# A change to a kernel

A Trainium2 kernel in raw Bass. Each change is traced through the code before it is run; then its result is given, and at the end why.

## The inputs

From the reference program:

~~~python
D_MODEL = 1024
BATCH = 1
SEQ = 512
DEPTH = 2
DEC_BATCH = 1
DEC_SEQ = 32
PAST_LEN = 256
CHUNK = 64
Q_BLOCK = 128
N_MEM = 256
MEM_HEADS = 4
MEM_HEAD = D_MODEL // MEM_HEADS
MEM_SCALE = MEM_HEAD ** -0.5
RG_WIDTH = D_MODEL // 4
RG_BLOCKS = 4
RG_BLOCK = RG_WIDTH // RG_BLOCKS
CONV_W = 4
LRU_C = 8.0
RW_HEADS = 4
RW_HEAD = 64
RW_WIDTH = RW_HEADS * RW_HEAD
RW_DECAY_LORA = 32
RW_A_LORA = 32
RW_G_LORA = 64
RW_IN = 3 * RW_WIDTH + RW_DECAY_LORA + RW_A_LORA + RW_G_LORA
RW_SPLITS = [RW_WIDTH, 2 * RW_WIDTH, 3 * RW_WIDTH, 3 * RW_WIDTH + RW_DECAY_LORA,
             3 * RW_WIDTH + RW_DECAY_LORA + RW_A_LORA]
GN_EPS = 64e-5
L2_EPS = 1e-12
MLA_HEADS = 8
QK_NOPE = 64
QK_ROPE = 32
V_HEAD = 64
Q_LORA = 256
KV_LORA = 128
MLA_IN = Q_LORA + KV_LORA + QK_ROPE
MLA_WIDTH = MLA_HEADS * V_HEAD
MLA_SCALE = (QK_NOPE + QK_ROPE) ** -0.5
ROPE_BASE = 10000.0
MIX_IN = 2 * RG_WIDTH + RW_IN + MLA_IN
MIX_SPLITS = [RG_WIDTH, 2 * RG_WIDTH, 2 * RG_WIDTH + RW_IN]
EPS = 1e-6
~~~

The reference program's inputs, by name, type and shape:

~~~text
x_prompt: float32 [1, 512, 1024]
x_sample: float32 [1, 32, 1024]
state_rg_conv: float32 [2, 1, 3, 256]
state_rg_h: float32 [2, 1, 256]
state_rw_shift: float32 [2, 1, 896]
state_rw_wkv: float32 [2, 1, 4, 64, 64]
cache_mla_ckv: float32 [2, 1, 256, 128]
cache_mla_krope: float32 [2, 1, 256, 32]
cache_mem_k: float32 [2, 1, 256, 4, 256]
cache_mem_v: float32 [2, 1, 256, 4, 256]
mem_prompt: float32 [1, 256, 1024]
norm_mix: float32 [2, 1024]
w_in: float32 [2, 1024, 1824]
rg_conv_w: float32 [2, 4, 256]
rg_conv_b: float32 [2, 256]
rg_wa: float32 [2, 4, 64, 64]
rg_ba: float32 [2, 256]
rg_wx: float32 [2, 4, 64, 64]
rg_bx: float32 [2, 256]
rg_lambda: float32 [2, 256]
rw_mu: float32 [2, 896]
rw_w0: float32 [2, 256]
rw_w2: float32 [2, 32, 256]
rw_a0: float32 [2, 256]
rw_a2: float32 [2, 32, 256]
rw_g2: float32 [2, 64, 256]
rw_k_k: float32 [2, 256]
rw_k_a: float32 [2, 256]
rw_r_k: float32 [2, 4, 64]
rw_gn_w: float32 [2, 256]
rw_gn_b: float32 [2, 256]
mla_q_norm: float32 [2, 256]
mla_kv_norm: float32 [2, 128]
mla_w_uq: float32 [2, 256, 8, 96]
mla_w_uk: float32 [2, 128, 8, 64]
mla_w_uv: float32 [2, 128, 8, 64]
w_out: float32 [2, 1024, 1024]
norm_mem: float32 [2, 1024]
norm_mem_kv: float32 [2, 1024]
mem_w_q: float32 [2, 1024, 4, 256]
mem_w_k: float32 [2, 1024, 4, 256]
mem_w_v: float32 [2, 1024, 4, 256]
mem_w_o: float32 [2, 4, 256, 1024]
norm_ffn: float32 [2, 1024]
ffn_w1: float32 [2, 1024, 4096]
ffn_w2: float32 [2, 4096, 1024]
norm_final: float32 [1024]
~~~

## The kernel

This version passes the check below. Parts that the changes do not touch are left out, as marked.

~~~python
import numpy as np
import concourse.bass as bass
from concourse import mybir
from contextlib import ExitStack
DEPTH, SEQ, DEC, PAST, D = 2, 512, 32, 256, 1024
T = SEQ + DEC
HALF_T = T // 2
KT = D // 128
MEM, MHEADS = 256, 4
RG_COLS, CONV = 2, 4
RGW = (CONV - 1) + SEQ + (CONV - 1) + DEC
XCW = RGW - (CONV - 1)
XH = XCW // 2 + 1
RWT = 7
RWW = 1 + SEQ + 1 + DEC
CH = 64
GRP = 128
NG = SEQ // GRP + 1
FR = SEQ + CH
NCH = FR // CH
HEADS, NOPE, ROPE = 8, 64, 32
QKD = NOPE + ROPE
BLOCKS = SEQ // 128
MKD = QKD + BLOCKS
KEYS = T + PAST
# ... lines 26 to 56 left out
IN = ["x6", "g0", "g1", "x2", "x3", "x0", "x1", "gate0", "gate1", "cq0", "cq1", "ckv", "x4", "x5", "kr"]
N_IN = len(IN)
# ... lines 59 to 73 left out
UNIT_LIST = DENSE + FFN
NU = len(UNIT_LIST)
# ... lines 76 to 88 left out
HALVES = 6
def _placed():
# ... lines 91 to 100 stand in the diff
        parity.append(normal % 2 if wide else None)
        normal += wide
    return half, freed, parity
HALF, FREED, PARITY = _placed()
BEFORE = [max((m for m in range(n) if PARITY[m] == PARITY[n]), default=None) for n in range(DEPTH * NU)]
# ... lines 106 to 117 left out
OUTS = [("y_out", (128, 8, T)), ("last_out", (DEPTH, 128, 30)), ("wkv_out", (DEPTH, 128, 2, 2, 64)),
        ("ckv_out", (DEPTH, 128, T)), ("kr_out", (DEPTH, ROPE, T)),
        ("memk_out", (DEPTH, 128, 8, MEM)), ("memv_out", (DEPTH, 128, 2, D))]
UNITS = [(h, b) for h in range(HEADS) for b in range(5)]
NORM_PARTS = [(0, 2 * GRP), (2 * GRP, T)]
# ... lines 123 to 129 stand in the diff
    if _u > 1 and UNITS[_u - 2][0] % 2:
        USES.append(("w", _u - 2))
    if _h + 1 < HEADS and _b < (2 if _h % 2 == 0 else 4):
        USES.append(("p", 4 * (_h + 1) + _b))
# ... lines 134 to 157 left out
def _rec_steps():
# ... lines 159 to 169 left out
    slots = [("factor", 0, i) for i in range(FACTOR_STEPS)] + first
    for pair in zip(*lanes):
        slots += pair
    return slots + lanes[1][-3:], FACTOR_STEPS + alone
# ... lines 174 to 180 stand in the diff
    for i in range(ALONE):
        order += "r" + (BESIDE_FACTORS[i] if i < FACTOR_STEPS else "a" * (1 + i % 2))
# ... lines 183 to 188 left out
PER_LAYER = {
# ... lines 190 to 193 left out
    "frames_zeroed": 1, "rows_kept": 2,
    "rg_conv": 1, "rg_z": 4, "rg_a": 2, "rg_scan": 1, "rg_gates": 1, "rg_gelu_in": 1, "rg_gelu": 1, "rg_ix": 1, "rg_ln": 1, "rg_q": 1,
# ... lines 196 to 202 stand in the diff
    "state_mm": NCH, "state_out": NCH, "y_out": NCH,
    "gn_sum": 4, "gn_mean": 2, "gn_sq": 2, "gn_var": 1, "gn_ln": 1, "gn_rstd": 2, "g_out": 2, "gn_gated": 2, "rw_y": 2,
    "lat_sq": 1, "lat_sum": 1, "lat_rstd": 1, "cq_n": 1, "ckv_n": 1, "kr_ready": 1,
    "cq_hi": 2, "cq_lo": 1, "uq_hi": HEADS, "uq_lo": HEADS, "marks": 1,
    "v_mm": 7, "v_out": 7, "q_mm": 2 * HEADS, "q_read": 2 * HEADS, "q_sum": 2 * HEADS, "q_hi": 2 * HEADS,
# ... lines 208 to 212 left out
def build(nc, wall, lw_d, vec_d, cst_d, x_d, mem_d, mks_d, mvs_d, outs):
# ... lines 214 to 218 left out
    with ctx:
        base = nc.sbuf_base + -nc.sbuf_base % 32
        def place(name, col, shape, dtype):
            return nc.alloc_sbuf_tensor_at(name, shape, dtype, offset=base + 4 * col)
        def sem(name):
            return ctx.enter_context(nc.semaphore(name))
        ARENA = 53216
        col = {}
        def carve(at, limit, **shapes):
            got = []
            for name, shape in shapes.items():
                col[name] = at
                got.append(place(name, at, (128,) + shape, F32)[(slice(None),) * (len(shape) + 1)])
                at += int(np.prod(shape))
                at += -at % 8
            assert at - 7 <= limit, (at, limit)
            col["end"] = at
            return got
# ... lines 237 to 239 left out
        FIX = col["end"]
# ... lines 241 to 244 left out
        MIX = FIX + 8 * T + HALVES * 1024
        xs, kk, cq, ckv, kr, rg, gate, raw, ell, bneg, aq, ak, aP, aPT = carve(
            MIX, ARENA, xs=(RWT, FR), kk=(2, FR), cq=(2, T), ckv=(T,), kr=(T,), rg=(2, RGW), gate=(2, T),
# ... lines 248 to 253 left out
        akH = place("akH", col["ak"], [128, 2, KEYS], F32R)
# ... lines 255 to 258 left out
        k_others, = carve(col["rg"] + 792, col["gate"] + 64, k_others=(KEYS - SEQ,))
        av, = carve(col["raw"] - 1024, col["ell"] - 2 * T, av=(7, 512))
        bonus, = carve(col["ell"] - 2 * T, col["ell"], bonus=(2, T))
        ra, rix, ru, e1, et = carve(col["aq"], ARENA - 1096, ra=(2, XCW), rix=(2, XCW), ru=(2, XCW), e1=(2, T),
                                    et=(T,))
# ... lines 264 to 274 stand in the diff
        ctx1 += carve(col["kk"], col["cq"], BK1=(2, 256))
        decay = ctx1.pop(5)
        LG, MG, XX, P, TK, BK = ([a, b] for a, b in zip(ctx0, ctx1))
        yrw = hT[:, 2:4, :]
        mem32, = carve(MIX, ARENA, mem32=(8, MEM))
# ... lines 280 to 282 left out
        oT, mq, mks, mvs, mkp, mvp, mP, mPT, sq = carve(
            MIX, ARENA, oT=(8, T), mq=(8, T), mks=(8, MEM), mvs=(2, D), mkp=(8, MEM), mvp=(2, D), mP=(3, 256),
# ... lines 285 to 299 left out
        def C(name, a, b, rows=slice(0, 128)):
            return cst[rows, CST[name] + a:CST[name] + b]
        def V(l, name, i=0):
            return vec[:, l, VEC[name] + i:VEC[name] + i + 1]
        def W(name, a, b, rows=slice(0, 128)):
            return lw[rows, LW[name] + a:LW[name] + b]
# ... lines 306 to 313 left out
        rope, swap, chunk_rows = slice(64, 96), slice(96, 128), slice(QKD, MKD)
# ... lines 315 to 319 left out
        def bank(i, a=0, b=512):
            return PS[:, i * 512 + a:i * 512 + b]
# ... lines 322 to 336 left out
        vstep, astep, setup_abs, setup_exp, setup_vec = (
            sem(n) for n in ("vstep", "astep", "setup_abs", "setup_exp", "setup_vec"))
        s = {n: sem(n) for n in PER_LAYER}
        before = dict(sq_ready=8, sq_added=7, rms_sum=1, rms_rstd=1)
        def at(l, name, i=1):
            return before.get(name, 0) + l * PER_LAYER[name] + i
# ... lines 343 to 379 left out
        def wait_tile(e, l, st, i):
            e.wait_ge(pe_done, tile_no(l, st, i) + 1)
        def wait_evac(e, l, st, i):
            eng, v = evac_value(l, UNIT[(st, i)])
# ... lines 384 to 390 stand in the diff
            if h % 2:
                return W("wa", 0, n) if b % 2 else odd_turned[:, 0:n]
            if b == 3:
                return W("uv", 0, n)
            at_ = (0, 128, 384, 0, 768)[b]
# ... lines 396 to 403 left out
        def values(j):
            return av[:, (j + 2) % 7, :]
        def wait_bank(e, l, use):
            same = [u for u in USES[:USES.index(use)] if bank_of(u) == bank_of(use)]
            if not same:
                return
            kind, n = same[-1]
            if kind == "v":
                e.wait_ge(s["v_out"], at(l, "v_out", n + 1))
            elif kind == "s":
                e.wait_ge(s["a_exp"], at(l, "a_exp", n + 1))
            elif kind == "w":
                e.wait_ge(s["a_o"], at(l, "a_o", weighed_no(n)))
            elif kind == "g":
                name = ("gn_mean", "gn_var", "gn_gated")[n]
                e.wait_ge(s[name], at(l, name))
            elif n % 4 < 2:
                e.wait_ge(s["q_read"], at(l, "q_read", 2 * (n // 4) + n % 4 + 1))
            else:
                e.wait_ge(s["k_out"], at(l, "k_out", 2 * (n // 4) + n % 4 - 1))
                e.wait_ge(s["k_kept"], at(l, "k_kept", n // 4 + n % 4 - 1))
# ... lines 425 to 454 left out
        def nth(kind, g, b=0):
            mine = [step for step in REC_STEPS if step[0] == kind]
# ... lines 457 to 498 left out
        def _(e):
# ... lines 500 to 536 left out
            for l in range(DEPTH):
# ... lines 538 to 561 left out
                for j in range(2):
                    e.tensor_copy(aqH[chunk_rows, j, :], C("cos", 0, T, chunk_rows))
                    ins = e.tensor_copy(akH[chunk_rows, j, 0:SEQ], C("maskk", 0, SEQ, chunk_rows))
# ... lines 565 to 601 left out
        def _(e):
            def mm(out, a, b, start=True, stop=True):
                return e.matmul(out, lhsT=a, rhs=b, start=start, stop=stop)
# ... lines 605 to 792 left out
            for l in range(DEPTH):
# ... lines 794 to 796 left out
                def tokens(g):
# ... lines 798 to 910 left out
                def state(g, c):
# ... lines 912 to 915 left out
                    src = pair(W("S0", 0, 128)) if n == NCH - 1 else S[:, n % 2, :, :]
# ... lines 917 to 924 left out
                def keep_busy(n):
                    for _ in range(n):
                        mm(bank(7), ident, C("reset", 0, 512))
# ... lines 928 to 975 left out
                def project(n):
                    h, p = n // 4, n % 4
                    wait_bank(e, l, ("p", n))
                    o = bank(bank_of(("p", n)))
                    a, b = PIECES[p]
                    if p < 2:
                        e.wait_ge(s["uq_lo"], at(l, "uq_lo", h + 1))
                        for k in range(2):
                            last = three(mm, o[:, 0:b - a], [uqH(l, h)[:, k, :], uq(lwL, h)[:, k, :]],
                                         [cqH(l, k)[:, a:b], cqL[:, k, a:b]], k == 0, k == 1)
                        last.then_inc(s["q_mm"], 1)
                    elif p == 2:
                        mm(o, W("uk", 64 * h, 64 * h + 128), ckv[:, 0:SEQ]).then_inc(s["k_mm"], 1)
                    else:
                        mm(o[:, 0:DEC], W("uk", 64 * h, 64 * h + 128), ckv[:, SEQ:T])
                        mm(o[:, DEC:DEC + PAST], W("uk", 64 * h, 64 * h + 128),
                           W("ckv", 0, PAST)).then_inc(s["k_mm"], 1)
                def score(u):
# ... lines 994 to 1009 left out
                    mm(o, aqL[0:QKD, j, q], akH[0:QKD, j, keys], False, True).then_inc(s["a_score"], 1)
# ... lines 1011 to 1026 left out
                def weigh(u):
# ... lines 1028 to 1036 left out
                    else:
                        for j in range(3):
                            for i, m in heads:
                                r = slice(0, 128) if j else slice(0, DEC)
                                last = mm(weighed(DEC)[rows_of[i % 2], :], values(4 + j)[r, 64 * i:64 * i + 64],
# ... lines 1042 to 1052 stand in the diff
                        score(u)
                        if u >= 2 and UNITS[u - 2][0] % 2:
                            weigh(u - 2)
                        yield
# ... lines 1057 to 1062 left out
                        yield
                    turn(len(UNITS) - 1)
                    weigh(len(UNITS) - 2)
                    yield
                    weigh(len(UNITS) - 1)
# ... lines 1068 to 1082 stand in the diff
                norm_squares(1)
                out_begun(l)
# ... lines 1085 to 1147 left out
        def _(e):
            steps = 0
            def act(out, in_, f, **kw):
                return e.activation(out, in_, f, **kw)
            def link(ins):
                nonlocal steps
                steps += 1
                ins.then_inc(astep, 1)
                e.wait_ge(astep, steps)
# ... lines 1157 to 1200 left out
            for l in range(DEPTH):
                def uq_hi(h):
# ... lines 1203 to 1207 left out
                    act(uqH(l, h), uq(lw, h), ACT.Copy).then_inc(s["uq_hi"], 1)
                for i in range(N_IN):
# ... lines 1210 to 1214 left out
                    elif i == 2:
                        e.wait_ge(s["low_ready"], at(l, "low_ready"))
                        act(xs[0:32, 6, 0:T], xs[0:32, 6, 0:T], ACT.Tanh)
                        act(xs[64:128, 6, 0:T], xs[64:128, 6, 0:T], ACT.Tanh, scale=0.5).then_inc(s["low_tanh"], 1)
# ... lines 1219 to 1245 left out
                    elif i == 7:
# ... lines 1247 to 1252 left out
                        act(ru, ru, ACT.Ln, scale=2.0, bias=K(C_TINY)).then_inc(s["rg_ln"], 1)
                        act(e1, e1, ACT.Exp, scale=-0.5).then_inc(s["kk_rstd"], 1)
                    elif i == 8:
                        e.wait_ge(s["rg_q"], at(l, "rg_q"))
                        act(ru, ru, ACT.Exp, scale=0.5).then_inc(s["rg_sq"], 1)
                    elif i == 11:
                        e.wait_ge(s["rg_gelu_in"], at(l, "rg_gelu_in"))
                        act(gx, gx, ACT.Tanh, scale=GELU_C).then_inc(s["rg_gelu"], 1)
                    elif i == 12:
                        wait_evac(e, l, "in", IN.index("ckv"))
                        act(lat_sq[:, 0:2, :], cq, ACT.Square)
                        act(lat_sq[:, 2, :], ckv, ACT.Square).then_inc(s["lat_sq"], 1)
                    elif i == 13:
                        e.wait_ge(s["lat_sum"], at(l, "lat_sum"))
                        act(lat_r[:, 0, :], Q(2), ACT.Ln, scale=1.0 / 256, bias=K(C_EPS))
                        link(act(lat_r[:, 1, :], Q(3), ACT.Ln, scale=1.0 / 128, bias=K(C_EPS)))
                        act(lat_r, lat_r, ACT.Exp, scale=-0.5).then_inc(s["lat_rstd"], 1)
# ... lines 1270 to 1283 stand in the diff
                    act(TK[x][r, 0:2, :], pair(bank(2 * x))[r], ACT.Copy)
                    act(BK[x][r], pair(bank(2 * x + 1))[r], ACT.Copy).then_inc(s["tok_out"], 1)
                def merged_out(g, b):
# ... lines 1287 to 1291 left out
                    else:
# ... lines 1293 to 1297 left out
                        act(TK[x][r, 2, :], bank(2 * x, 256, 512)[r, :], ACT.Copy).then_inc(s["mv_out"], 1)
                def solved_out(g):
                    x, r = lane_of(g), live(g)
                    e.wait_ge(s["solve"], at(l, "solve", nth("solve", g)))
# ... lines 1302 to 1310 stand in the diff
                        elif kind == "solve":
                            solved_out(g)
                        yield
                def norm_early(i):
# ... lines 1315 to 1317 left out
                    elif i == 2:
                        e.wait_ge(s["gn_var"], at(l, "gn_var"))
                        link(act(rstd_early, rstd_early, ACT.Ln, scale=1.0 / 64, bias=K(C_GN)))
                        act(rstd_early, rstd_early, ACT.Exp, scale=-0.5).then_inc(s["gn_rstd"], 1)
                def sums_kept():
                    e.wait_ge(s["gn_sum"], at(l, "gn_sum", 2))
                    act(rstd_early, norm_sums(l, 0), ACT.Copy).then_inc(s["gn_var"], 1)
                def group_norm():
                    e.wait_ge(s["y_out"], at(l, "y_out", NCH))
# ... lines 1327 to 1338 left out
                    act(norm_rstd(1), norm_sums(l, 1), ACT.Ln, scale=1.0 / 64, bias=K(C_GN)).then_inc(s["gn_ln"], 1)
                    e.wait_ge(s["gn_ln"], at(l, "gn_ln"))
                    act(norm_rstd(1), norm_rstd(1), ACT.Exp, scale=-0.5).then_inc(s["gn_rstd"], 1)
# ... lines 1342 to 1344 left out
                def queries_hi(n):
                    h, p = n // 4, n % 4
                    e.wait_ge(s["q_sum"], at(l, "q_sum", 2 * h + p + 1))
                    a, b = PIECES[p]
                    act(aqH[0:QKD, h % 2, a:b], hT[0:QKD, h % 2, a:b], ACT.Copy).then_inc(s["q_hi"], 1)
                def keys_hi(n):
                    h, p = n // 4, n % 4
                    if h >= 2:
                        e.wait_ge(s["a_score"], at(l, "a_score", 5 * (h - 1)))
                    a, b = PIECES[p]
                    if h % 2:
                        e.wait_ge(s["k_kept"], at(l, "k_kept", h - 1 + p - 1))
                        act(akH[0:64, 1, a:b], keys_kept(h - 1, p), ACT.Copy).then_inc(s["k_hi"], 1)
                        return
                    e.wait_ge(s["k_mm"], at(l, "k_mm", h + p - 1))
                    o = bank(bank_of(("p", n)), 0, b - a)
                    act(akH[0:64, 0, a:b], o[0:64, :], ACT.Copy).then_inc(s["k_hi"], 1)
                    if h:
                        e.wait_ge(s["k_out"], at(l, "k_out", 2 * h))
                    act(keys_kept(h, p), o[64:128, :], ACT.Copy).then_inc(s["k_kept"], 1)
                def turned_out(u):
# ... lines 1366 to 1369 left out
                    else:
                        act(turned(u)[0:DEC, 0:DEC], bank(6, 0, DEC)[0:DEC, :], ACT.Copy)
                        last = act(pair(turned(u)[:, DEC:3 * DEC]), pair(bank(6, 128, 384))[:, :, 0:DEC], ACT.Copy)
                    last.then_inc(s["a_T_out"], 1)
                def head_out(u):
                    h, b = UNITS[u]
                    n = 128 if b < 4 else DEC
# ... lines 1377 to 1385 stand in the diff
                            head_out(u - 2)
                        e.wait_ge(s["a_max"], at(l, "a_max", u + 1))
                        act(aP[0:n, u % 2, 0:nk], bank(bank_of(("s", u)), 0, nk)[0:n, :], ACT.Exp, scale=MLA_SCALE,
# ... lines 1389 to 1405 left out
                        yield
                    turned_out(len(UNITS) - 1)
                    head_out(len(UNITS) - 2)
# ... lines 1409 to 1423 stand in the diff
                for i in range(8):
                    ahead(l, "out", i)
# ... lines 1426 to 1428 left out
                    if l == 0 and i == 4:
                        e.wait_ge(mem_sum, 1)
                        link(act(mrs, bank(6, 0, MEM), ACT.Ln, scale=1.0 / D, bias=K(C_EPS)))
                        act(mrs, mrs, ACT.Exp, scale=-0.5).then_inc(mem_rstd, 1)
                    if i == 5:
                        e.wait_ge(s["mem_scaled"], at(l, "mem_scaled"))
                        act(memH[:, :, :], mem32, ACT.Copy).then_inc(s["mem_hi"], 1)
                    wait_evac(e, l, "out", i)
                    square(3 * l + 1, i)
                for st in ("mk", "mv"):
                    for i in range(8):
# ... lines 1440 to 1449 left out
                        if st == "mk":
                            act(mkp[:, i, :], bank(2 * PARITY[tile_no(l, st, i)], 0, 256),
                                ACT.Copy).then_inc(evac["act"], 1)
                        else:
                            o = values_bank(l, i) * 512
                            act(mvp[:, :, 128 * i - 128:128 * i + 128], pair(PS[:, o:o + 1024])[:, :, 0:256],
                                ACT.Copy).then_inc(evac["act"], 1)
# ... lines 1457 to 1469 left out
                def attention_mem():
                    for kind, n in MEM_STEPS:
# ... lines 1472 to 1477 left out
                        elif kind == "turn":
# ... lines 1479 to 1481 left out
                            act(mPT[:, h % 2, :, 128 * b:128 * b + m], pair(bank(6, 0, 256))[:, :, 0:m],
                                ACT.Copy).then_inc(s["m_T_out"], 1)
                        elif kind == "weigh":
                            a, b = ((0, SEQ), (SEQ, T))[n % 2]
                            e.wait_ge(s["m_pv"], at(l, "m_pv", n + 1))
                            act(oT[:, n // 2, a:b], bank(mem_bank(n), 0, b - a), ACT.Copy).then_inc(s["m_o"], 1)
# ... lines 1488 to 1555 left out
        def _(e):
            steps = 0
            def link(ins):
                nonlocal steps
                steps += 1
                ins.then_inc(vstep, 1)
                e.wait_ge(vstep, steps)
# ... lines 1563 to 1580 left out
            def mixed_lo(l, h_from, src, k, j):
                e.wait_ge(s["h_hi"], at(l, "h_hi", h_from + j + 1))
                tt(hL[:, k, :], src[:, k, :], plain(hH[:, k, :]), ALU.subtract).then_inc(s["h_ready"], 1)
# ... lines 1584 to 1586 left out
            def residual(l, st, i):
# ... lines 1588 to 1591 left out
                tt(xT[:, k, :], ps, xT[:, k, :], ALU.add).then_inc(evac["dve"], 1)
# ... lines 1593 to 1603 left out
            for k in range(1, 8):
# ... lines 1605 to 1607 left out
                tt(sq[:, 0, :], sq[:, 0, :], oT[:, k, :], ALU.add).then_inc(s["sq_added"], 1)
# ... lines 1609 to 1622 left out
            for l in range(DEPTH):
# ... lines 1624 to 1629 left out
                def uq_lo(h):
                    e.wait_ge(s["uq_hi"], at(l, "uq_hi", h + 1))
                    tt(uq(lwL, h), uq(lw, h), plain(uqH(l, h)), ALU.subtract).then_inc(s["uq_lo"], 1)
                for i, name in enumerate(IN):
# ... lines 1634 to 1638 left out
                    elif i == 14:
                        for k in range(2):
# ... lines 1641 to 1646 stand in the diff
                        tt(raw[:, t, 1:1 + SEQ], ps[:, 0:SEQ], rs[:, 0:SEQ], ALU.mult)
                        tt(raw[:, t, 2 + SEQ:RWW], ps[:, SEQ:T], rs[:, SEQ:T], ALU.mult).then_inc(evac["dve"], 1)
                        wait_evac(e, l, "in", i)
                        tt(xs[:, t, 0:SEQ], raw[:, t, 0:SEQ], raw[:, t, 1:1 + SEQ], ALU.subtract)
                        link(tt(xs[:, t, SEQ:T], raw[:, t, 1 + SEQ:RWW - 1], raw[:, t, 2 + SEQ:RWW], ALU.subtract))
                        stt(xs[:, t, 0:SEQ], xs[:, t, 0:SEQ], V(l, "mu", t), raw[:, t, 1:1 + SEQ], ALU.mult, ALU.add)
                        ins = stt(xs[:, t, SEQ:T], xs[:, t, SEQ:T], V(l, "mu", t), raw[:, t, 2 + SEQ:RWW],
                                  ALU.mult, ALU.add)
                        if t == 6:
                            ins.then_inc(s["low_ready"], 1)
                        else:
                            link(ins)
                        if t in (2, 3):
                            ins = ts(kk[:, t - 2, 0:T], xs[:, t, 0:T], V(l, "k_k", t - 2), None, ALU.mult)
                            if t == 3:
                                ins.then_inc(s["kk_raw"], 1)
                    elif name[:2] == "cq":
                        tt(cq[:, t, :], ps, rs, ALU.mult).then_inc(evac["dve"], 1)
                    elif name == "ckv":
                        tt(ckv, ps, rs, ALU.mult).then_inc(evac["dve"], 1)
                    elif name == "kr":
                        tt(kr[rope, :], ps[rope, :], C("cos", 0, T, rope), ALU.mult)
                        tt(aq[rope, 0, :], ps[swap, :], C("sin", 0, T, swap), ALU.mult).then_inc(evac["dve"], 1)
                        wait_evac(e, l, "in", i)
                        link(tt(kr[rope, :], kr[rope, :], aq[rope, 0, :], ALU.add))
                        tt(kr[rope, :], kr[rope, :], rs[rope, :], ALU.mult).then_inc(s["kr_ready"], 1)
                    elif name[0:2] == "ga":
                        tt(gate[:, t, :], ps, rs, ALU.mult).then_inc(evac["dve"], 1)
                    else:
# ... lines 1676 to 1680 left out
                        for j in range(1, CONV):
                            ins = stt(xc[:, t, :], rg[:, t, j:j + XCW], V(l, "conv_w", 2 * j + t), xc[:, t, :],
# ... lines 1683 to 1685 left out
                        if t:
                            ins.then_inc(s["rg_conv"], 1)
# ... lines 1688 to 1694 left out
                    elif i == 6:
                        e.wait_ge(s["rg_gates"], at(l, "rg_gates"))
                        stt(rix, rix, 1.0, xc, ALU.add, ALU.mult).then_inc(s["rg_ix"], 1)
                    elif i == 7:
                        e.wait_ge(s["rg_ln"], at(l, "rg_ln"))
                        tt(ru, ru, xc, ALU.subtract).then_inc(s["rg_q"], 1)
# ... lines 1701 to 1709 left out
                    elif i == 9:
                        for t in range(2):
                            e.tensor_tensor_scan(rh[:, t, 0:SEQ], ra[:, t, 0:SEQ], rix[:, t, 0:SEQ], 0.0, ALU.mult,
                                                 ALU.add)
                            ins = e.tensor_tensor_scan(rh[:, t, SEQ:T], ra[:, t, SEQ + 3:XCW], rix[:, t, SEQ + 3:XCW],
                                                       V(l, "h0", t), ALU.mult, ALU.add)
                        ins.then_inc(s["rg_scan"], 1)
# ... lines 1717 to 1721 left out
                    elif i == 11:
                        e.wait_ge(s["rg_gelu"], at(l, "rg_gelu"))
                        link(stt(gate, gx, 1.0, gate, ALU.add, ALU.mult))
                        e.wait_ge(s["rows_kept"], at(l, "rows_kept", 1))
                        stt(rgo, gate, 0.5, rh, ALU.mult, ALU.mult).then_inc(s["rg_done"], 1)
                    elif i == 12:
                        for t in range(2):
# ... lines 1729 to 1734 stand in the diff
                            ins = stt(cq[:, t, :], cq[:, t, :], V(l, "q_norm", t), lat_r[:, 0, :], ALU.mult, ALU.mult)
                        ins.then_inc(s["cq_n"], 1)
                    elif i == 13:
                        e.wait_ge(s["rows_kept"], at(l, "rows_kept", 2))
                        for t in range(2):
# ... lines 1740 to 1756 stand in the diff
                        tt(be, bneg, ke, ALU.mult)
                        tt(ke, xs[:, 2:4, :], ke, ALU.mult)
                        tt(afr[:, 0, :, :], kk, afr[:, 0, :, :], ALU.mult)
                        return
                    tt(kf, xs[:, 2:4, :], bf, ALU.mult)
                    tt(bf, bneg, bf, ALU.mult)
                    tt(afr[:, 1, :, :], xs[:, 0:2, :], afr[:, 1, :, :], ALU.mult).then_inc(s["factors"], 1)
                def score_l_out(g):
# ... lines 1765 to 1769 left out
                    tt(pair(P[x].rearrange("p a n -> p (a n)"))[q], two_banks(x, 256, 384, q),
                       bc(C("lev", 0, 128, q), 2), ALU.mult).then_inc(s["score_l_out"], 1)
                def score_m_out(g):
                    x, r = lane_of(g), live(g)
                    e.wait_ge(s["score_m"], at(l, "score_m", nth("score_m", g)))
                    tt(pair(MG[x].rearrange("p a n -> p (a n)"))[r], two_banks(x, 0, 256, r),
                       bc(C("mask2", 0, 256, r), 2), ALU.mult).then_inc(s["score_m_out"], 1)
# ... lines 1777 to 1788 left out
                def blocks_out(g):
# ... lines 1790 to 1794 left out
                    for c in chunks_of(g):
                        ins = tt(rp[:, c, :, :], pair(bank(2 * x + c, 256, 384)), afr[:, 1, :, frames(g, c)], ALU.add)
                    ins.then_inc(s["blocks_out"], 1)
                def states_out(g, c):
                    x, n = lane_of(g), 2 * g + c
                    e.wait_ge(s["state_mm"], at(l, "state_mm", nth("state", g, c)))
                    m = min(CH, T - CH * n)
                    e.tensor_copy(S[:, 2 if n == NCH - 1 else (n + 1) % 2, :, :], pair(bank(2 * x + c, 128, 256))).then_inc(s["state_out"], 1)
                    e.tensor_copy(yrw[:, :, CH * n:CH * n + m], pair(bank(2 * x + c, 384, 512))[:, :, 0:m])\
                        .then_inc(s["y_out"], 1)
# ... lines 1805 to 1812 stand in the diff
                            score_m_out(g)
                        elif kind == "cross":
# ... lines 1815 to 1822 left out
                def norm_mean(i):
                    y = yrw[:, :, slice(*NORM_PARTS[i])]
                    e.wait_ge(s["gn_sum"], at(l, "gn_sum", 2 * i + 1))
                    stt(y, norm_sums(l, i), -1.0 / 64, y, ALU.mult, ALU.add).then_inc(s["gn_mean"], 1)
                def norm_gated(i):
# ... lines 1828 to 1830 left out
                    for t in range(2):
                        gated = norm_sums(l, i, True)[:, t, :]
                        stt(yrw[:, t, cols], yrw[:, t, cols], V(l, "gn_w", t), gated, ALU.mult, ALU.mult)
                        ins = stt(bonus[:, t, cols], bonus[:, t, cols], V(l, "gn_b", t), gated, ALU.add, ALU.mult)
                    ins.then_inc(s["gn_gated"], 1)
                    e.wait_ge(s["gn_gated"], at(l, "gn_gated", i + 1))
                def norm_end(i):
# ... lines 1838 to 1840 left out
                    tt(y, y, bonus[:, :, slice(*NORM_PARTS[i])], ALU.add).then_inc(s["rw_y"], 1)
# ... lines 1842 to 1853 left out
                def queries_out(n):
# ... lines 1855 to 1862 left out
                    tt(rs[rope, a:b], ps[swap, :], C("sin", a, b, swap), ALU.mult).then_inc(s["q_read"], 1)
                    e.wait_ge(s["q_read"], at(l, "q_read", i))
                    tt(q[rope, :], q[rope, :], rs[rope, a:b], ALU.add).then_inc(s["q_sum"], 1)
                def queries_lo(n):
                    h, p = n // 4, n % 4
                    e.wait_ge(s["q_hi"], at(l, "q_hi", 2 * h + p + 1))
                    a, b = PIECES[p]
                    tt(aqL[0:QKD, h % 2, a:b], hT[0:QKD, h % 2, a:b], plain(aqH[0:QKD, h % 2, a:b]),
                       ALU.subtract).then_inc(s["q_out"], 1)
                def rotary_keys_lo(j):
                    tt(akL(l, j)[rope, 0:T], kr[rope, :], plain(akH[rope, j, 0:T]), ALU.subtract)
                    tt(akL(l, j)[rope, T:KEYS], W("kr", 0, PAST, rope), plain(akH[rope, j, T:KEYS]), ALU.subtract)
                def keys_lo(n):
                    h, p = n // 4, n % 4
                    e.wait_ge(s["k_hi"], at(l, "k_hi", 2 * h + p - 1))
                    a, b = PIECES[p]
                    if h % 2:
                        e.wait_ge(s["k_kept"], at(l, "k_kept", h - 1 + p - 1))
                        whole = keys_kept(h - 1, p)
                    else:
                        whole = bank(bank_of(("p", n)), 0, b - a)[0:64, :]
                    tt(akL(l, h % 2)[0:64, a:b], whole, plain(akH[0:64, h % 2, a:b]),
                       ALU.subtract).then_inc(s["k_out"], 1)
# ... lines 1886 to 1890 left out
                def normalise(u, name, p, n, nk):
                    e.wait_ge(s[name + "_exp"], at(l, name + "_exp", u + 1))
                    r = stat[0:n, 22 + u % 2:23 + u % 2]
                    link(e.reciprocal(r, stat[0:n, 20 + u % 2:21 + u % 2]))
                    m = p[0:n, u % 2, 0:nk]
                    ts(m, m, r, None, ALU.mult).then_inc(s[name + "_norm"], 1)
# ... lines 1897 to 1917 stand in the diff
                            norm_mean(0)
                        elif u == NORM_UNITS[2]:
# ... lines 1920 to 1938 left out
                for i in range(8):
                    ahead(l, "out", i)
                    if i == 4:
                        e.wait_ge(mem_rstd, 1)
                        e.wait_ge(tokens_ld, 16 * (l + 1))
                        for k in range(8):
                            ins = stt(mem32[:, k, :], mem32[:, k, :], V(l, "g_memkv", k), mrs, ALU.mult, ALU.mult)
                        ins.then_inc(s["mem_scaled"], 1)
                    if i == 6:
                        e.wait_ge(s["mem_hi"], at(l, "mem_hi"))
                        tt(memL[:, :, :], mem32, plain(memH[:, :, :]), ALU.subtract).then_inc(s["memn"], 1)
# ... lines 1950 to 2068 left out
def _constants(norm_final):
# ... lines 2070 to 2074 left out
    row, col = i[:, None], i[None, :]
# ... lines 2076 to 2101 left out
def kernel(**inputs):
# ... lines 2103 to 2110 left out
    for name, src in _VECTORS.items():
# ... lines 2112 to 2116 left out
    def put(name, at, m, r=slice(0, 128)):
        lw[:, r, LW[name] + at:LW[name] + at + m.shape[-1]] = m
    for name, src in (("wa", "rg_wa"), ("wx", "rg_wx")):
# ... lines 2120 to 2138 left out
    place = {"x": rw0, "cq": mla0, "ckv": mla0 + 256, "g": 0, "gate": 256}
# ... lines 2140 to 2170 left out
    ins = [nc.dram_tensor(k, v.shape, F32, kind="ExternalInput").ap() for k, v in arrays.items()]
# ... lines 2172 to 2184 left out
    ckv = o["ckv_out"].transpose(0, 2, 1)[:, None]
    kr = o["kr_out"].transpose(0, 2, 1)[:, None]
# ... lines 2187 to 2191 left out
~~~

## The check

Each version is built for the chip and then run in the instruction-level simulator with its race detector on. The run must end, and the outputs must be finite and agree with the reference within bounds. A version can fail by a data race, a semaphore race, a deadlock, NaN or inf, wrong values, a read of memory that it has not written, or a refusal by the build. The simulator fills memory that was never written with NaN and refuses most reads of bytes that still belong to an earlier tile. The race detector takes semaphore waits and drains, with what follows from them, as order. Queue order serves between TensorE's matmuls and transposes, except in the row-tile case below; on another engine it does not order a compute instruction's write after an earlier compute instruction's read, whatever the distance. It also counts as data races, when nothing orders them, two engines on one PSUM bank and 32-partition quadrant, reads included; two matmuls from different row tiles of one tiling mode into one bank and quadrant; and two Pool instructions in which different Q7 cores both read or both write the same 16 partitions, the cores being counted from each operand's start partition. A wait on an engine's compute instruction covers its earlier compute instructions. Most reads of SBUF or PSUM bytes last written under another tensor's name are refused, padding included.

## Change 1, to the kernel above

~~~diff
--- before.py
+++ after.py
@@ -91,10 +91,10 @@
     half, freed, parity, owner, at_, normal = [], [], [], [-1] * HALVES, 0, 0
     for n in range(DEPTH * NU):
         wide = UNIT_LIST[n % NU][0] != "f1"
-        at_ += wide and at_ % 2
+        at_ += -at_ % HALVES if n % NU == 0 else wide and at_ % 2
         mine = [at_ % HALVES] + [at_ % HALVES + 1] * wide
         half.append(mine[0])
-        freed.append(max(owner[h] for h in mine))
+        freed.append(max([owner[h] for h in mine] + freed[-1:]))
         for h in mine:
             owner[h] = n
         at_ += len(mine)
@@ -123,7 +123,7 @@
 NORM_UNITS = (34, 36, 37)
 OUT_ROWS = (0, 1, 4, 5, 6, 7, 2, 3)
 PIECES = [(0, T // 2), (T // 2, T), (0, SEQ), (SEQ, KEYS)]
-USES = [("v", j) for j in range(7)] + [("p", p) for p in (2, 3, 0, 1)]
+USES = [("p", 0), ("p", 1), ("v", 0), ("p", 2), ("p", 3)] + [("v", j) for j in range(1, 7)]
 FIRST = len(USES)
 for _u, (_h, _b) in enumerate(UNITS):
     USES.append(("s", _u))
@@ -174,7 +174,7 @@
 FACTOR_STEPS = 5
 REC_STEPS, ALONE = _rec_steps()
 ATT_STEPS = 2 + 2 * len(UNITS) + 1
-KEEP_BUSY = {0: 3, 2: 2, 3: 1, 4: 2}
+KEEP_BUSY = {2: 2, 3: 1, 4: 2}
 BESIDE_FACTORS = ("", "aaa", "aaa", "a", "a")
 def _turns():
     order = ""
@@ -196,7 +196,7 @@
     "rg_sq": 1, "rg_done": 1,
     "low_ready": 1, "low_tanh": 1, "low_z": 4, "low_gate": 4, "kk_raw": 1, "kk_sq": 1, "kk_sum": 2,
     "kk_rstd": 1, "rk_ready": 1, "rk_sum": 2, "bonus": 2,
-    "decay_cum": 1, "decay_exp": 1, "factors": 1,
+    "decay_cum": 2, "decay_exp": 1, "factors": 1,
     "tok_T": NG, "tok_out": NG, "score_l": NG, "score_l_out": NG, "score_m": NG, "score_m_out": NG,
     "cross": CROSSES, "cross_out": CROSSES, "merge": CROSSES + NG, "merge_out": CROSSES + NG,
     "mv": NG, "mv_out": NG, "solve": NG, "solve_out": NG, "blocks": NG, "blocks_out": NG,
@@ -264,11 +264,21 @@
         gx, lat_sq, lat_r, e2 = carve(col["aq"], ARENA - 1096, gx=(2, T), lat_sq=(3, T), lat_r=(2, T), e2=(2, T))
         xc, = carve(ARENA - 1096, ARENA, xc=(2, XCW))
         rh = rgo = xc[:, :, 0:T]
-        afr, bf, kf, be, ke = carve(FIX, MIX, afr=(2, 2, FR), bf=(2, FR), kf=(2, FR), be=(2, FR), ke=(2, FR))
+        afr, bf, be = carve(FIX, MIX, afr=(2, 2, FR), bf=(2, FR), be=(2, FR))
+        SIDE = HALVES * 512
+        KF = [col["end"], FIX + 8 * T + SIDE + 448]
+        kf = place("kf", KF[0], [128, 2, KF[1] - KF[0]], F32)[:, :, 0:FR]
+        P0, = carve(KF[0] + FR, MIX, P=(4, CH))
+        KE = [col["end"], KF[1] + FR]
+        ke = place("ke", KE[0], [128, 2, KE[1] - KE[0]], F32)[:, :, 0:FR]
+        assert KF[0] >= FIX + 8 * T and KF[0] + FR <= FIX + 8 * T + 1024 <= KE[0] and KE[0] + FR <= FIX + 8 * T + 2048
+        assert KF[1] + FR <= FIX + 8 * T + SIDE + 1024 <= KE[1] and KE[1] + FR <= FIX + 8 * T + SIDE + 2048
+        assert all(HALF[l * NU + 12 + i] == 2 * i for l in range(DEPTH) for i in range(3))
+        TK0, BK0, LG0 = carve(KE[0] + FR, KF[1], TK=(3, 256), BK=(2, 256), LG=(4, 128))
+        MG0, XX0, S = carve(KE[1] + FR, MIX, MG=(4, 128), XX=(2, 4, CH), S=(3, 2, CH))
+        ctx0 = [LG0, MG0, XX0, P0, TK0, BK0]
         Lc, le = kf, ke
         one = dict(LG=(4, 128), MG=(4, 128), XX=(2, 4, CH), P=(4, CH))
-        ctx0 = carve(col["end"], MIX, **one, TK=(3, 256), BK=(2, 256))
-        S, = carve(col["end"], MIX, S=(3, 2, CH))
         ctx1 = carve(col["ell"], col["aq"], **{n + "1": v for n, v in one.items()})
         rstd_early, = carve(col["end"], col["aq"], rstd_early=(2, 2 * GRP))
         ctx1 += carve(col["rg"], col["gate"] + 64, TK1=(3, 256), decay=(NCH, 2))
@@ -384,7 +394,7 @@
             e.wait_ge(evac[eng], v)
         def bank_of(use):
             i = USES.index(use)
-            return 4 + (i % 2 if i < FIRST else use[0] != "s")
+            return 4 + (i % 3 if i < FIRST else use[0] != "s")
         def turned(u):
             h, b = UNITS[u]
             n = 128 * b + 128 if b < 4 else 3 * DEC
@@ -1042,11 +1052,19 @@
                                           m[r, DEC * j:DEC * j + DEC], j == 0, j == 2)
                     last.then_inc(s["a_pv"], 1)
                 def attention():
-                    keep_busy(5)
                     e.wait_ge(s["cq_lo"], at(l, "cq_lo"))
-                    for p in range(2):
-                        project(p)
-                        yield
+                    project(0)
+                    yield
+                    for kind, n in USES[1:FIRST]:
+                        if kind == "p":
+                            project(n)
+                            continue
+                        src = ckv[:, 128 * n:128 * n + (128 if n < 4 else DEC)] if n < 5 else \
+                            W("ckv", 128 * (n - 5), 128 * (n - 4))
+                        wait_bank(e, l, ("v", n))
+                        mm(bank(bank_of(("v", n)))[0:src.shape[-1], :], src, W("uv", 0, 512)).then_inc(s["v_mm"], 1)
+                    wait_evac(e, l, "in", N_IN - 1)
+                    yield
                     for u, (h, b) in enumerate(UNITS):
                         if u in KEEP_BUSY:
                             keep_busy(KEEP_BUSY[u])
@@ -1068,15 +1086,6 @@
                 e.wait_ge(lw_rest, 16 * (l + 1))
                 e.wait_ge(s["ckv_n"], at(l, "ckv_n"))
                 e.wait_ge(s["bonus"], at(l, "bonus", 2))
-                for kind, n in USES[:FIRST - 2]:
-                    if kind == "p":
-                        project(n)
-                        continue
-                    src = ckv[:, 128 * n:128 * n + (128 if n < 4 else DEC)] if n < 5 else \
-                        W("ckv", 128 * (n - 5), 128 * (n - 4))
-                    wait_bank(e, l, ("v", n))
-                    mm(bank(bank_of(("v", n)))[0:src.shape[-1], :], src, W("uv", 0, 512)).then_inc(s["v_mm"], 1)
-                wait_evac(e, l, "in", N_IN - 1)
                 weave(recurrence(), attention())
                 norm_sum(1)
                 norm_gate(1)
@@ -1270,14 +1279,28 @@
                         e.wait_ge(s["cq_n"], at(l, "cq_n"))
                         for k in range(2):
                             act(cqH(l, k), cq[:, k, :], ACT.Copy).then_inc(s["cq_hi"], 1)
+                        for j in range(2):
+                            act(akH[rope, j, T:KEYS], W("kr", 0, PAST, rope), ACT.Copy)
                 def decays():
-                    e.wait_ge(s["decay_cum"], at(l, "decay_cum"))
+                    e.wait_ge(s["decay_cum"], at(l, "decay_cum", 1))
                     act(decay.rearrange("p n t -> p t n"),
                         Lc.rearrange("p t (n i) -> p t n i", i=CH)[:, :, :, CH - 1], ACT.Exp, scale=-1.0)
                     act(ke, le, ACT.Exp)
-                    act(afr[:, 0, :, :], afr[:, 0, :, :], ACT.Exp, scale=-1.0)
+                    wait_tile(e, l, "in", N_IN - 1)
                     act(bf, Lc, ACT.Exp)
-                    act(afr[:, 1, :, :], Lc, ACT.Exp, scale=-1.0).then_inc(s["decay_exp"], 1)
+                    act(afr[:, 1, :, :], Lc, ACT.Exp, scale=-1.0)
+                def decays_left():
+                    e.wait_ge(s["decay_cum"], at(l, "decay_cum", 2))
+                    act(afr[:, 0, :, :], afr[:, 0, :, :], ACT.Exp, scale=-1.0).then_inc(s["decay_exp"], 1)
+                def rotary_keys_hi(j):
+                    e.wait_ge(s["kr_ready"], at(l, "kr_ready"))
+                    act(akH[rope, j, 0:T], kr[rope, :], ACT.Copy)
+                def values_out(j):
+                    if j == 5:
+                        e.wait_ge(s["rg_done"], at(l, "rg_done"))
+                    n = DEC if j == 4 else 128
+                    e.wait_ge(s["v_mm"], at(l, "v_mm", j + 1))
+                    act(values(j)[0:n, :], bank(bank_of(("v", j)))[0:n, :], ACT.Copy).then_inc(s["v_out"], 1)
                 def tokens_out(g):
                     x, r = lane_of(g), live(g)
                     e.wait_ge(s["tok_T"], at(l, "tok_T", nth("tokens", g)))
@@ -1302,9 +1325,7 @@
                     act(TK[x][r, 1:3, :], pair(bank(2 * x))[r], ACT.Copy).then_inc(s["solve_out"], 1)
                 def recurrence():
                     for kind, g, b in REC_STEPS:
-                        if kind == "factor" and b == 2:
-                            decays()
-                        elif kind == "tokens":
+                        if kind == "tokens":
                             tokens_out(g)
                         elif kind == "merge":
                             merged_out(g, b)
@@ -1377,9 +1398,19 @@
                     e.wait_ge(s["a_pv"], at(l, "a_pv", weighed_no(u)))
                     act(hT[:, 4 + h // 2, 128 * b:128 * b + n], weighed(n), ACT.Copy).then_inc(s["a_o"], 1)
                 def attention():
-                    for p in range(2):
-                        queries_hi(p)
-                        yield
+                    values_out(0)
+                    queries_hi(0)
+                    yield
+                    keys_hi(2)
+                    queries_hi(1)
+                    keys_hi(3)
+                    for j in range(1, 5):
+                        values_out(j)
+                    decays_left()
+                    for j in range(5, 7):
+                        values_out(j)
+                    rotary_keys_hi(1)
+                    yield
                     for u, (h, b) in enumerate(UNITS):
                         n, nk = (128, 128 * b + 128) if b < 4 else (DEC, KEYS - SEQ)
                         if u >= 2 and UNITS[u - 2][0] % 2:
@@ -1409,15 +1440,8 @@
                     yield
                     head_out(len(UNITS) - 1)
                 e.wait_ge(s["rows_kept"], at(l, "rows_kept", 2))
-                for kind, j in USES[:FIRST - 2]:
-                    if kind == "p":
-                        keys_hi(j)
-                        continue
-                    if j == 5:
-                        e.wait_ge(s["rg_done"], at(l, "rg_done"))
-                    n = DEC if j == 4 else 128
-                    e.wait_ge(s["v_mm"], at(l, "v_mm", j + 1))
-                    act(values(j)[0:n, :], bank(bank_of(("v", j)))[0:n, :], ACT.Copy).then_inc(s["v_out"], 1)
+                decays()
+                rotary_keys_hi(0)
                 e.wait_ge(s["frames_zeroed"], at(l, "frames_zeroed"))
                 weave(recurrence(), attention())
                 group_norm()
@@ -1641,6 +1665,9 @@
                             e.wait_ge(s["cq_hi"], at(l, "cq_hi", k + 1))
                             ins = tt(cqL[:, k, :], cq[:, k, :], plain(cqH(l, k)), ALU.subtract)
                         ins.then_inc(s["cq_lo"], 1)
+                        by_chunk = lambda m: m.rearrange("p t (n i) -> p t n i", i=CH)
+                        end = by_chunk(Lc)[:, :, :, CH - 1:CH].to_broadcast([128, 2, NCH, CH])
+                        tt(by_chunk(le), by_chunk(Lc), end, ALU.subtract).then_inc(s["decay_cum"], 1)
                     ps = take_tile(l, "in", i)
                     t = int(name[-1]) if name[-1].isdigit() else 0
                     if name[0] == "x":
@@ -1729,6 +1756,10 @@
                             ins = stt(e2[:, t, :], xs[:, t, 0:T], V(l, "r_k", t), xs[:, 2 + t, 0:T],
                                       ALU.mult, ALU.mult)
                         ins.then_inc(s["rk_ready"], 1)
+                        for t in range(2):
+                            ins = e.tensor_tensor_scan(Lc[:, t, :], C("reset", 0, FR), ell[:, t, :], 0.0, ALU.mult,
+                                                       ALU.add)
+                        link(ins)
                         e.wait_ge(s["lat_rstd"], at(l, "lat_rstd"))
                         stt(ckv, ckv, V(l, "kv_norm"), lat_r[:, 1, :], ALU.mult, ALU.mult).then_inc(s["ckv_n"], 1)
                         for t in range(2):
@@ -1740,17 +1771,6 @@
                             e.wait_ge(s["rk_sum"], at(l, "rk_sum", t + 1))
                             tt(bonus[:, t, :], Q(2 + t), xs[:, 4 + t, 0:T], ALU.mult).then_inc(s["bonus"], 1)
                 e.wait_ge(s["frames_zeroed"], at(l, "frames_zeroed"))
-                def decay_sums(i):
-                    if i == 0:
-                        for t in range(2):
-                            ins = e.tensor_tensor_scan(Lc[:, t, :], C("reset", 0, FR), ell[:, t, :], 0.0, ALU.mult,
-                                                       ALU.add)
-                        link(ins)
-                        return
-                    tt(afr[:, 0, :, :], Lc, ell, ALU.subtract)
-                    by_chunk = lambda m: m.rearrange("p t (n i) -> p (t n) i", i=CH)
-                    end = by_chunk(Lc)[:, :, CH - 1:CH].to_broadcast([128, 2 * NCH, CH])
-                    tt(by_chunk(le), by_chunk(Lc), end, ALU.subtract).then_inc(s["decay_cum"], 1)
                 def factors(i):
                     if i == 3:
                         e.wait_ge(s["decay_exp"], at(l, "decay_exp"))
@@ -1805,8 +1825,8 @@
                 def recurrence():
                     for kind, g, b in REC_STEPS:
                         if kind == "factor":
-                            if b != 2:
-                                (decay_sums if b < 2 else factors)(b)
+                            if b > 2:
+                                factors(b)
                         elif kind == "score_l":
                             score_l_out(g)
                         elif kind == "score_m":
@@ -1897,21 +1917,18 @@
                 def size(b):
                     return (128, 128 * b + 128) if b < 4 else (DEC, KEYS - SEQ)
                 def attention():
-                    for j in range(2):
-                        e.tensor_copy(akH[rope, j, 0:T], kr[rope, :])
-                        ins = e.tensor_copy(akH[rope, j, T:KEYS], W("kr", 0, PAST, rope))
-                    link(ins)
-                    rotary_keys_lo(0)
-                    keys_lo(2)
-                    keys_lo(3)
+                    e.wait_ge(s["kr_ready"], at(l, "kr_ready"))
                     queries_out(0)
                     yield
                     queries_out(1)
+                    keys_lo(2)
                     queries_lo(0)
+                    rotary_keys_lo(0)
+                    queries_lo(1)
+                    keys_lo(3)
+                    tt(afr[:, 0, :, :], Lc, ell, ALU.subtract).then_inc(s["decay_cum"], 1)
                     yield
                     for u, (h, b) in enumerate(UNITS):
-                        if u == 0:
-                            queries_lo(1)
                         maximum(u, "a", *size(b), MLA_SCALE, bank_of(("s", u)))
                         yield
                         if u == NORM_UNITS[0]:
~~~

### Trace

1. Hunks in order.
- `_placed`: a layer's first unit is aligned to half 0 and `FREED` becomes monotone.
- `USES`: the first eleven uses become p0, p1, v0, p2, p3, v1..v6.
- `KEEP_BUSY` loses entry 0.
- `decay_cum` counts 2 per layer.
- Carving: `kf`, `ke`, `P0`, `TK0`, `BK0`, `LG0`, `MG0`, `XX0`, `S` move inside FIX..MIX.
- `bank_of`: early uses take banks 4, 5, 6.
- PE: values and key projections move into `attention()`, and `wait_evac` of the last input tile goes with them.
- ACT: the `akH` rope copies arrive, `decays` is split and moved before the weave, and values and keys join `attention()`.
- DVE: the `Lc` scan moves to i == 12, `le` to i == 14, and `Lc - ell` to the second attention step. The rope copies and their `link` go.

2. Placement of weights. `at_ += -at_ % HALVES if n % NU == 0 else wide and at_ % 2`: at n = 0 this adds 0. Tiles 0, 1, 2 take halves 0, 2, 4, tile 12 has at_ = 24 and takes half 0, and tiles 13 and 14 take 2 and 4. Layer 1 starts at a multiple of 6 and repeats this. The printed assert on `HALF` holds. `max([...] + freed[-1:])` has an empty tail at n = 0 and is legal; a skipped half keeps an older owner, and the monotone maximum covers it.

3. Space, in columns relative to FIX + 8T (8T = 4352). afr 2304 + bf 1152 + be 1152 = 4608, so KF[0] = 256 and kf row 0 is 256..832. P0 is 832..1088. KE[0] = 1088, with ke row 0 at 1088..1664. SIDE = 3072, KF[1] = 3520, so kf row 1 is 3520..4096 and KE[1] = 4096..4672. TK 768 + BK 512 + LG 512 from 1664 ends at 3456, below 3520. MG 512 + XX 512 + S 384 from 4672 ends at 6080, below 6144. All asserts hold. No accessed ranges coincide; the declared tails of `kf` and `ke` past MIX are sliced away by `[:, :, 0:FR]`.

4. Is `Lc` written while its columns still hold live weights? The asserts treat a side as six halves of 512, so tile 12 has 0..1024 and tile 13 has 1024..2048 in each side. `kf` lies in tile 12's columns, `ke` in tile 13's. The scan sits in the `elif i == 12` block beside `rk_ready`, which by its position follows `take_tile(l, "in", 12)`; so PE has finished tile 12. `le` is written in the i == 14 block, after tile 13 was taken. `bf` and `afr` over the FIX area come after `wait_tile(e, l, "in", N_IN - 1)`. The loader's wait for later units is left out; the old layout filled the same span to MIX during the recurrence.

5. Operands of the new `le`: `by_chunk` keeps t and n apart, giving three free dims [2, 9, 64] with t step 3264 (or 3008 for `le`), and `end` repeats with step 0. The Trainium skill's page on DVE scalar operands names tensor_tensor's layout as three 3-D patterns, and the SBUF page says partitions are carried separately, so three free dims fit. The steps fit 16 bits.

6. The scan reads `ell[:, t, :]` over FR = 576, with T = 544. Are frames 544..575 written? DVE's `frames_zeroed` wait still stands after the input loop, so the scan now precedes it. At i == 11 DVE waits `rows_kept` 1. If the same engine zeroes the frames before keeping rows, that wait covers it, but those lines are left out. This stays open and counts as risk.

7. PSUM banks: p0→4, p1→5, v0→6, p2→4, p3→5, v1→6, v2→4, v3→5, v4→6, v5→4, v6→5. `wait_bank` gives p2: q_read 1; p3: q_read 2; v1: v_out 1; v2: k_out 1 and k_kept 1; v3: k_out 2 and k_kept 2; v4, v5, v6: v_out 2, 3, 4. Score 0 in bank 4 follows v5 and waits v_out 6; the first bank-5 use after v6 waits v_out 7. Bank 6 is next used by `turn`; `normalise` waits `a_exp`, an ACT instruction later than all `values_out`. Earlier users of bank 6 through Q are closed by PE's `bonus` 2 wait, as far as printed.

8. Deadlock walk. PE: p0, p1, v0, p2. ACT: `values_out(0)`, `queries_hi(0)` on q_sum 1, `keys_hi(2)` on k_mm 1, `queries_hi(1)`, `keys_hi(3)`. DVE: `queries_out(0)`, `queries_out(1)`, `keys_lo(2)` on k_hi 1, `queries_lo(0)`, `rotary_keys_lo(0)`, `queries_lo(1)` on q_hi 2, `keys_lo(3)`, then decay_cum 2. PE's v2 and v3 get their k_out; ACT's values 1..4 follow; `decays_left` finds decay_cum 2; values 5 and 6 need v_out 3 and 4, already given. Factor 3 on DVE comes after `BESIDE_FACTORS[1]`'s "aaa", so decay_exp is given. Before the weave, `decays` needs decay_cum 1, whose DVE block needs ACT's cq_hi, earlier in ACT. Each generator still yields twice before the units. No cycle.

9. `rotary_keys_lo(0)` now follows `keys_lo(2)`. Could score 0 read `akL` rope rows early, if it waits only k_out 1? PE waited k_out 2 for v3 before any score, which covers it. `rotary_keys_lo(0)` reads ACT's `akH`: `keys_lo(2)` waited k_hi 1, later on ACT than `rotary_keys_hi(0)`. `rotary_keys_lo(1)` has its call left out; at any place after a `normalise` its read of ACT's `akH` is covered by a_exp.

10. `akH[rope, j, T:KEYS]` at ACT's i == 14 lands over scratch: if `aq` is (2, T), `ak` starts at aq + 1088, where `lat_sq` (1088..2720) lies. PE's reads of it ended by `lat_sum`, awaited at i == 13; `rix` and `ru` were earlier still. `W("kr")` needs its load; ACT's wait for it is not printed, though `uq_hi` reads the same table earlier.

11. Writes after reads on DVE. `queries_out(0)` writes `rs[rope]`, read by the last `kr` product; the new `kr_ready` wait closes it in place of the removed `link`. `kf` in factors 4 overwrites `Lc`, read by DVE's `Lc - ell`: decay_cum 2 → ACT → decay_exp → DVE closes that. `Lc` before `le` has `link(ins)`.

12. Earlier key copies: `keys_kept` used to follow the rg_done wait. Now k_mm follows PE's `bonus` wait, and bonus follows rg_done on DVE, which covers it. `decay` over `rg` follows ACT's `rows_kept` 2.

13. Weighing: no printed line gives a fault. The riskiest new access is the `ell` padding read before `frames_zeroed`, closed only through `rows_kept` 1 if the unseen order is as supposed; a failure there would be a race or a read of memory that it has not written. Next come the early `akH` and `W("kr")` accesses. The forecast is a pass.

Verdict before the run: it passes the check (chance of passing: 68 in 100).

### Result

The version passed the check. It also gave the right result on a Trainium2 chip.

## Why change 1 passed

A near version failed with a data race:

~~~text
RaceCondition: Single-core race (core 0)
WRITE(rs_56) without proper synchronization with prior op READ(rs_56) which is DVE instruction #157, but this WRITE is only synchronized with DVE instructions through #156.
Prior Instruction I-20115 : DVE TensorTensor wait:S[vstep]>=48 out=[dt.float32@kr_68_set+34816:[[544, 32], [1, 544]]] in=[dt.float32@kr_68_set+34816:[[544, 32], [1, 544]], dt.float32@rs_56_set+34816:[[544, 32], [1, 544]]] op=AluOpType.mult  update:S[kr_ready]++1
[cut]
~~~

From that version to this one:

~~~diff
--- before.py
+++ after.py
@@ -95,5 +95,5 @@
         mine = [at_ % HALVES] + [at_ % HALVES + 1] * wide
         half.append(mine[0])
-        freed.append(max(owner[h] for h in mine))
+        freed.append(max([owner[h] for h in mine] + freed[-1:]))
         for h in mine:
             owner[h] = n
@@ -1918,4 +1918,5 @@
                     return (128, 128 * b + 128) if b < 4 else (DEC, KEYS - SEQ)
                 def attention():
+                    e.wait_ge(s["kr_ready"], at(l, "kr_ready"))
                     queries_out(0)
                     yield
~~~

The easiest break is in DVE's own stream. For `kr`, the last input tile, the final product `tt(kr[rope, :], kr[rope, :], rs[rope, :], ALU.mult)` reads `rs` and increments `kr_ready`; `queries_out(0)` then writes `rs[rope, a:b]`. By the check's rule, DVE queue order does not order a write after an earlier read.

In the kernel before the change the rope copies into `akH` followed that product on DVE, and their `link(ins)` waited for the last copy, which covers earlier DVE instructions. The change moves the copies to ACT and that `link` goes with them. `e.wait_ge(s["kr_ready"], at(l, "kr_ready"))`, now first in DVE's `attention()`, takes its place.

The near version lacks it. Its message names the reader: DVE instruction #157, a multiply on `kr` and `rs` that updates `kr_ready`, waiting `vstep` 48. Order reached only #156, likely the linked add before it. The writer is not named, but is likely the sine product in `queries_out(0)`, the first write of `rs` in `attention()`. PE's `project(0)` gives no cover: its printed waits come from `cq_lo`, `uq_lo`, `bonus` and others, none from #157.

The chip run was right; whether the near version goes wrong there is not run.

The trace in hindsight. The forecast was right. Step 11 decided it: it saw that the new `kr_ready` wait closes the `rs` overwrite in place of the removed `link`, which the near run confirms. Recounted, the columns, banks and semaphore values stand. Step 10 is false in one point: by the line numbers the `akH[rope, j, T:KEYS]` copies stand in ACT's `elif i == 13` block, after `lat_rstd`, not at i == 14. They still follow that block's `lat_sum` wait, so its conclusion holds.

Step 13 ranked the `ell` padding riskier than `rs`. Step 6 left that padding open on unseen lines; the simulator pass settles that no unwritten read or race was found there. Step 10 leaned on an assumed place for `ak` and an unprinted load wait, and steps 4 and 8 on the unseen loader and `weave`; the run raised no fault in any of them.

To carry over. When work moves from a non-TensorE engine to another, list what the removed block's waits also covered, above all a later write on the same engine over bytes an earlier instruction there still reads, and find the wait that now orders the pair.
